# Weight-split routing by time to use, look-ahead cap in the retention projections, PSUM bank tags for the down-projection partial steps, and completion of the memory load between layers

A Trainium2 kernel in Tile, reviewed for correctness before it was run.

## The reference

~~~python
import jax
import jax.numpy as jnp
from jax import lax
import numpy as np
D_MODEL = 1024
BATCH = 1
SEQ = 512
DEPTH = 2
DEC_BATCH = 8
DEC_SEQ = 8
PAST_LEN = 2048
PAGE_SIZE = 128
RET_HEADS = 8
RET_DK = 64
RET_DV = 128
RET_CHUNK = 128
SWA_HEADS = 8
SWA_KV_HEADS = 2
SWA_GROUP = SWA_HEADS // SWA_KV_HEADS
SWA_HD = 64
WINDOW = 128
MEM_HEADS = 4
MEM_HD = 128
N_MEM = 256
D_FF = 4 * D_MODEL
ROPE_THETA = 10000.0
LN_EPS = 1e-5
GN_EPS = 1e-5
ALPHA = (2 * DEPTH) ** 0.25
BETA = (8 * DEPTH) ** -0.25
RET_QK_W = RET_HEADS * RET_DK
RET_V_W = RET_HEADS * RET_DV
SWA_Q_W = SWA_HEADS * SWA_HD
SWA_KV_W = SWA_KV_HEADS * SWA_HD
MEM_W = MEM_HEADS * MEM_HD
IN_WIDTHS = (RET_QK_W, RET_QK_W, RET_V_W, RET_V_W, SWA_Q_W, SWA_KV_W, SWA_KV_W, MEM_W, D_MODEL, D_MODEL, D_MODEL)
IN_IS_VALUE = (False, False, True, False, False, False, True, False, False, False, False)
IN_W = sum(IN_WIDTHS)
IN_OFFSETS = [int(o) for o in np.cumsum(IN_WIDTHS)[:-1]]
kernel_name = 'hybrid_retention_sinkswa_memxattn_step'
F32 = jnp.float32
def layer_norm(x, g, b):
    xf = x.astype(F32)
    mu = jnp.mean(xf, -1, keepdims=True)
    var = jnp.mean(jnp.square(xf - mu), -1, keepdims=True)
    return ((xf - mu) * lax.rsqrt(var + LN_EPS) * g.astype(F32) + b.astype(F32)).astype(x.dtype)
def rope(x, pos):
    half = x.shape[-1] // 2
    inv = jnp.power(ROPE_THETA, -jnp.arange(half, dtype=F32) / half)
    ang = pos.astype(F32)[:, None] * inv[None, :]
    cos = jnp.cos(ang)[:, None, :]
    sin = jnp.sin(ang)[:, None, :]
    xf = x.astype(F32)
    x1, x2 = xf[..., :half], xf[..., half:]
    return jnp.concatenate([x1 * cos - x2 * sin, x2 * cos + x1 * sin], -1).astype(x.dtype)
def ret_log_gamma():
    return jnp.log1p(-jnp.exp2(-5.0 - jnp.arange(RET_HEADS, dtype=F32)))
def retention_chunk(q, k, v, s0):
    L = q.shape[1]
    lg = ret_log_gamma()
    idx = jnp.arange(L, dtype=F32)
    diff = idx[:, None] - idx[None, :]
    decay = jnp.where(diff >= 0, jnp.exp(lg[:, None, None] * jnp.maximum(diff, 0.0)), 0.0)
    qf = q.astype(F32)
    kf = k.astype(F32) * (RET_DK ** -0.5)
    vf = v.astype(F32)
    s0 = s0.astype(F32)
    scores = jnp.einsum('bihd,bjhd->bhij', qf, kf) * decay
    o = jnp.einsum('bhij,bjhe->bihe', scores, vf)
    o = o + jnp.einsum('bihd,bhde->bihe', qf, s0) * jnp.exp(lg[None, :] * (idx[:, None] + 1.0))[None, :, :, None]
    w_end = jnp.exp(lg[None, :] * (L - 1.0 - idx[:, None]))
    s_new = jnp.exp(lg * L)[None, :, None, None] * s0 + jnp.einsum('bjhd,bjhe,jh->bhde', kf, vf, w_end)
    return o, s_new
def retention_prompt(q, k, v):
    B, S = q.shape[:2]
    n = S // RET_CHUNK
    def blocks(t):
        return jnp.moveaxis(t.reshape(B, n, RET_CHUNK, *t.shape[2:]), 1, 0)
    def step(s, qkv):
        o, s = retention_chunk(qkv[0], qkv[1], qkv[2], s)
        return s, o
    s0 = jnp.zeros((B, RET_HEADS, RET_DK, RET_DV), F32)
    s_end, o = lax.scan(step, s0, (blocks(q), blocks(k), blocks(v)))
    return jnp.moveaxis(o, 0, 1).reshape(B, S, RET_HEADS, RET_DV), s_end
def group_norm(o, g):
    mu = jnp.mean(o, -1, keepdims=True)
    var = jnp.mean(jnp.square(o - mu), -1, keepdims=True)
    return (o - mu) * lax.rsqrt(var + GN_EPS) * g.astype(F32)
def band_mask(tq, tk, off):
    i = jnp.arange(tq)[:, None]
    j = jnp.arange(tk)[None, :]
    return (j <= i + off) & (j > i + off - WINDOW)
def sink_window_attend(q, k, v, valid, sinks):
    s = jnp.einsum('bnqhgd,bnkhd->bnhgqk', q.astype(F32), k.astype(F32)) * (SWA_HD ** -0.5)
    s = jnp.where(valid[None, :, None, None], s, -jnp.inf)
    sink = jnp.broadcast_to(sinks.astype(F32).reshape(SWA_KV_HEADS, SWA_GROUP)[None, None, :, :, None, None],
                            s.shape[:-1] + (1,))
    p = jax.nn.softmax(jnp.concatenate([s, sink], -1), axis=-1)[..., :-1]
    return jnp.einsum('bnhgqk,bnkhd->bnqhgd', p, v.astype(F32))
def swa_prompt(q, k, v, sinks):
    B, S = q.shape[:2]
    n = S // WINDOW
    qb = q.reshape(B, n, WINDOW, SWA_KV_HEADS, SWA_GROUP, SWA_HD)
    kb = k.reshape(B, n, WINDOW, SWA_KV_HEADS, SWA_HD)
    vb = v.reshape(B, n, WINDOW, SWA_KV_HEADS, SWA_HD)
    def with_prev(t):
        prev = jnp.concatenate([jnp.zeros_like(t[:, :1]), t[:, :-1]], axis=1)
        return jnp.concatenate([prev, t], axis=2)
    j = jnp.arange(2 * WINDOW)
    not_pad = (jnp.arange(n)[:, None, None] > 0) | (j >= WINDOW)[None, None, :]
    valid = band_mask(WINDOW, 2 * WINDOW, WINDOW)[None] & not_pad
    o = sink_window_attend(qb, with_prev(kb), with_prev(vb), valid, sinks)
    return o.reshape(B, S, SWA_KV_HEADS, SWA_GROUP, SWA_HD)
def swa_sample(q, k_ctx, v_ctx, sinks):
    T = q.shape[1]
    lb = k_ctx.shape[1] - T
    valid = band_mask(T, lb + T, lb)[None]
    o = sink_window_attend(q[:, None], k_ctx[:, None], v_ctx[:, None], valid, sinks)
    return o[:, 0]
def mem_kv(mem, w):
    B, M, _ = mem.shape
    k, v = jnp.split(mem @ w, 2, axis=-1)
    return k.reshape(B, M, MEM_HEADS, MEM_HD), v.reshape(B, M, MEM_HEADS, MEM_HD)
def mem_attend(q, km, vm):
    s = jnp.einsum('bthd,bmhd->bhtm', q.astype(F32), km.astype(F32)) * (MEM_HD ** -0.5)
    p = jax.nn.softmax(s, axis=-1)
    return jnp.einsum('bhtm,bmhd->bthd', p, vm.astype(F32))
def in_proj(x, w_in, pos):
    B, T, _ = x.shape
    rq, rk, rv, rg, sq, sk, sv, mq, g_ret, g_swa, g_mem = jnp.split(x @ w_in, IN_OFFSETS, axis=-1)
    rq = rope(rq.reshape(B, T, RET_HEADS, RET_DK), pos)
    rk = rope(rk.reshape(B, T, RET_HEADS, RET_DK), pos)
    rv = rv.reshape(B, T, RET_HEADS, RET_DV)
    sq = rope(sq.reshape(B, T, SWA_HEADS, SWA_HD), pos).reshape(B, T, SWA_KV_HEADS, SWA_GROUP, SWA_HD)
    sk = rope(sk.reshape(B, T, SWA_KV_HEADS, SWA_HD), pos)
    sv = sv.reshape(B, T, SWA_KV_HEADS, SWA_HD)
    mq = mq.reshape(B, T, MEM_HEADS, MEM_HD)
    return rq, rk, rv, rg, sq, sk, sv, mq, g_ret, g_swa, g_mem
def finish_layer(x, ret_o, rg, g_ret, swa_o, g_swa, mem_o, g_mem,
                 gn_g, w_br_ret, w_br_swa, w_br_mem, w_out, ln1_g, ln1_b, w_up, w_down, ln2_g, ln2_b):
    B, T, _ = x.shape
    dt = x.dtype
    ret_b = (jax.nn.silu(rg.astype(F32)) * group_norm(ret_o, gn_g).reshape(B, T, RET_V_W)).astype(dt) @ w_br_ret
    swa_b = swa_o.reshape(B, T, SWA_Q_W).astype(dt) @ w_br_swa
    mem_b = mem_o.reshape(B, T, MEM_W).astype(dt) @ w_br_mem
    merged = jax.nn.sigmoid(g_ret) * ret_b + jax.nn.sigmoid(g_swa) * swa_b + jax.nn.sigmoid(g_mem) * mem_b
    x = layer_norm(ALPHA * x + merged @ w_out, ln1_g, ln1_b)
    h = jnp.square(jax.nn.relu(x @ w_up))
    return layer_norm(ALPHA * x + h @ w_down, ln2_g, ln2_b)
def setup_inputs(seed: int = 0) -> dict:
    key = jax.random.key(seed)
    ks = jax.random.split(key, 24)
    def nrm(k, shape, s=1.0):
        return jax.random.normal(k, shape, F32) * s
    buf = min(WINDOW, PAST_LEN)
    col_scale = jnp.asarray(np.concatenate(
        [np.full((w,), BETA if isv else 1.0, np.float32) for w, isv in zip(IN_WIDTHS, IN_IS_VALUE)]))
    mem_scale = jnp.asarray(np.concatenate([np.ones((MEM_W,), np.float32), np.full((MEM_W,), BETA, np.float32)]))
    return {
        'x_prompt': nrm(ks[0], (BATCH, SEQ, D_MODEL)),
        'x_sample': nrm(ks[1], (DEC_BATCH, DEC_SEQ, D_MODEL)),
        'state_ret': nrm(ks[2], (DEPTH, DEC_BATCH, RET_HEADS, RET_DK, RET_DV), 0.5),
        'cache_swa_k': nrm(ks[3], (DEPTH, DEC_BATCH, buf, SWA_KV_HEADS, SWA_HD)),
        'cache_swa_v': nrm(ks[4], (DEPTH, DEC_BATCH, buf, SWA_KV_HEADS, SWA_HD), BETA),
        'cache_mem_k': nrm(ks[5], (DEPTH, DEC_BATCH, N_MEM, MEM_HEADS, MEM_HD)),
        'cache_mem_v': nrm(ks[6], (DEPTH, DEC_BATCH, N_MEM, MEM_HEADS, MEM_HD), BETA),
        'mem_prompt': nrm(ks[7], (BATCH, N_MEM, D_MODEL)),
        'w_in': nrm(ks[8], (DEPTH, D_MODEL, IN_W), D_MODEL ** -0.5) * col_scale,
        'w_br_ret': nrm(ks[9], (DEPTH, RET_V_W, D_MODEL), RET_V_W ** -0.5 * BETA),
        'w_br_swa': nrm(ks[10], (DEPTH, SWA_Q_W, D_MODEL), SWA_Q_W ** -0.5 * BETA),
        'w_br_mem': nrm(ks[11], (DEPTH, MEM_W, D_MODEL), MEM_W ** -0.5 * BETA),
        'w_out': nrm(ks[12], (DEPTH, D_MODEL, D_MODEL), D_MODEL ** -0.5 * BETA),
        'w_mem_kv': nrm(ks[13], (DEPTH, D_MODEL, 2 * MEM_W), D_MODEL ** -0.5) * mem_scale,
        'attn_sinks': nrm(ks[14], (DEPTH, SWA_HEADS), 0.5),
        'ret_gn_g': 1.0 + nrm(ks[15], (DEPTH, RET_HEADS, RET_DV), 0.02),
        'ln1_g': 1.0 + nrm(ks[16], (DEPTH, D_MODEL), 0.02),
        'ln1_b': nrm(ks[17], (DEPTH, D_MODEL), 0.02),
        'w_up': nrm(ks[18], (DEPTH, D_MODEL, D_FF), D_MODEL ** -0.5),
        'w_down': nrm(ks[19], (DEPTH, D_FF, D_MODEL), D_FF ** -0.5 * BETA),
        'ln2_g': 1.0 + nrm(ks[20], (DEPTH, D_MODEL), 0.02),
        'ln2_b': nrm(ks[21], (DEPTH, D_MODEL), 0.02),
    }
def reference(x_prompt, x_sample, state_ret, cache_swa_k, cache_swa_v, cache_mem_k, cache_mem_v, mem_prompt,
              w_in, w_br_ret, w_br_swa, w_br_mem, w_out, w_mem_kv, attn_sinks, ret_gn_g,
              ln1_g, ln1_b, w_up, w_down, ln2_g, ln2_b):
    pos_p = jnp.arange(x_prompt.shape[1], dtype=jnp.int32)
    pos_s = PAST_LEN + jnp.arange(x_sample.shape[1], dtype=jnp.int32)
    xp, xs = x_prompt, x_sample
    ret_p, swk_p, swv_p, mk_p, mv_p = [], [], [], [], []
    ret_s, swk_s, swv_s = [], [], []
    for l in range(DEPTH):
        lw = (ret_gn_g[l], w_br_ret[l], w_br_swa[l], w_br_mem[l], w_out[l],
              ln1_g[l], ln1_b[l], w_up[l], w_down[l], ln2_g[l], ln2_b[l])
        rq, rk, rv, rg, sq, sk, sv, mq, g_r, g_s, g_m = in_proj(xp, w_in[l], pos_p)
        ret_o, s_p = retention_prompt(rq, rk, rv)
        swa_o = swa_prompt(sq, sk, sv, attn_sinks[l])
        mk, mv = mem_kv(mem_prompt, w_mem_kv[l])
        mem_o = mem_attend(mq, mk, mv)
        xp = finish_layer(xp, ret_o, rg, g_r, swa_o, g_s, mem_o, g_m, *lw)
        nbp = min(WINDOW, sk.shape[1])
        ret_p.append(s_p)
        swk_p.append(sk[:, -nbp:])
        swv_p.append(sv[:, -nbp:])
        mk_p.append(mk)
        mv_p.append(mv)
        rq, rk, rv, rg, sq, sk, sv, mq, g_r, g_s, g_m = in_proj(xs, w_in[l], pos_s)
        ret_o, s_s = retention_chunk(rq, rk, rv, state_ret[l])
        k_ctx = jnp.concatenate([cache_swa_k[l].astype(sk.dtype), sk], axis=1)
        v_ctx = jnp.concatenate([cache_swa_v[l].astype(sv.dtype), sv], axis=1)
        swa_o = swa_sample(sq, k_ctx, v_ctx, attn_sinks[l])
        mem_o = mem_attend(mq, cache_mem_k[l], cache_mem_v[l])
        xs = finish_layer(xs, ret_o, rg, g_r, swa_o, g_s, mem_o, g_m, *lw)
        nbs = min(WINDOW, k_ctx.shape[1])
        ret_s.append(s_s)
        swk_s.append(k_ctx[:, -nbs:])
        swv_s.append(v_ctx[:, -nbs:])
    return (xp, xs, jnp.stack(ret_p), jnp.stack(swk_p), jnp.stack(swv_p), jnp.stack(mk_p), jnp.stack(mv_p),
            jnp.stack(ret_s), jnp.stack(swk_s), jnp.stack(swv_s))
_drawn_inputs = setup_inputs
def setup_inputs(seed=0):
    import zlib
    import numpy as np
    out = dict(_drawn_inputs(seed))
    spreads = {}
    factors = {'cache_mem_k': 8.0,
     'cache_mem_v': 7.905,
     'w_br_swa': 3.853,
     'w_br_mem': 7.388,
     'attn_sinks': 26.405,
     'ret_gn_g': 31.846}
    for name, (base, spread) in spreads.items():
        noise = np.random.default_rng([zlib.crc32(name.encode()), seed]).standard_normal(out[name].shape)
        drawn = base * np.exp(spread * noise) if base else spread * noise
        out[name] = jnp.asarray(drawn.astype(out[name].dtype))
    for name, factor in factors.items():
        out[name] = (out[name] * factor).astype(out[name].dtype)
    return out
~~~

## The kernel before

This version passed the check below.

Parts that the change does not touch are left out, as marked.

~~~python
import numpy as np
import concourse.bass as bass
import concourse.bacc as bacc
import concourse.tile as tile
from concourse import mybir
from concourse.bass_utils import run_bass_kernel_spmd
F32 = mybir.dt.float32
F32R = mybir.dt.float32r
I32 = mybir.dt.int32
AF = mybir.ActivationFunctionType
ALU = mybir.AluOpType
AX = mybir.AxisListType
PSUM = bass.MemoryType.PSUM
DRAM = bass.MemoryType.DRAM
P = 128
D = 1024
SEQ = 512
DEPTH = 2
NB = 8
NT = 8
PAST = 2048
EPS = 1e-5
ALPHA = (2 * DEPTH) ** 0.25
NG = {"A": 288, "B": 288}
OFF = {"A": 0, "B": 288}
POFF = {"A": 32, "B": 0}
SOFF = {"A": 0, "B": 256}
TOK = SEQ + NB * NT
UNITS = 154
ORDER_DH = (0, 2, 1, 3)
SKEW_WO = 8
SKEW_UP = 8
LOOK = 24.0
EARLY = 0.4
EARLY_PE = -0.8
LEAD = 4.0
DN_SKEW = 7
START = 3
STEP = 2
CAP_M = 4
WARM = 8
XFROM = 5
N_T = 38
BLOCKS = 7
SHUF = [(i + 16) % 32 for i in range(32)]
NEG = -1.0e30
COLS = dict(zip(
    ("rq", "rk", "rv", "rg", "sq", "sk", "sv", "mq", "gr", "gs", "gm"),
    (0, 512, 1024, 2048, 3072, 3584, 3712, 3840, 4352, 5376, 6400)))
def head_perm():
    n = np.arange(64)
    q, r = n // 32, n % 32
# ... lines 53 to 55 left out
def unit_order():
# ... lines 57 to 60 left out
    for m in range(8):
        o += [("gr", m), ("br", m)]
    o += [("mq", m) for m in range(4)]
    for g, b in (("gs", "bs"), ("gm", "bm")):
        for i in range(4):
            o += [(g, 2 * i), (g, 2 * i + 1), (b, i)]
    o += [("wo", m) for m in range(8)]
    o += [("up", m) for m in range(8)] + [("dh", 0, j) for j in ORDER_DH]
    for q in range(2, 8):
        for j in range(2):
            o += [("ua", q, j), ("ub", q, j)]
            if q < 7:
                o += [("dh", q - 1, k) for k in ORDER_DH[2 * j:2 * j + 2]]
    o += [("dn", m) for m in range(8)]
    return o
def pack_weights(w_in, w_br_ret, w_br_swa, w_br_mem, w_out, w_mem_kv, w_up, w_down):
# ... lines 77 to 86 left out
    for l in range(DEPTH):
        wb_swa = w_br_swa[l][swa_rows]
        for u, key in enumerate(order):
# ... lines 90 to 96 left out
            elif k == "sk":
                v = full(w_in[l], COLS[k] + np.concatenate([perm, 64 + perm]))
            elif k in ("sv", "rg", "mq", "gr", "gs", "gm"):
                v = full(w_in[l], COLS[k] + m * P + np.arange(P))
            elif k == "rv":
# ... lines 102 to 110 left out
            elif k == "br":
                v = full(w_br_ret[l], m * P + np.arange(P))
            elif k == "bs":
                v = half(wb_swa, m)
            elif k == "bm":
                v = half(w_br_mem[l], m)
            elif k == "wo":
# ... lines 118 to 120 left out
            elif k in ("ua", "ub"):
# ... lines 122 to 124 left out
                v = np.concatenate([f[:, :4], g[:, 4:]], 1)
            elif k == "dh":
                rows = w_down[l][m * 512:(m + 1) * 512]
                v = np.concatenate([rows[:, (2 * key[2] + i) * P:(2 * key[2] + i + 1) * P].reshape(4, P, P).transpose(1, 0, 2)
# ... lines 129 to 133 left out
def make_consts():
# ... lines 135 to 138 left out
    pos = by_group(np.arange(SEQ), np.tile(PAST + np.arange(NT), NB)).astype(np.float32)
# ... lines 140 to 147 left out
    rope = np.stack([np.tile(cosT, (2, 1)), np.tile(sinT, (2, 1))], 1).astype(np.float32)
# ... lines 149 to 187 left out
    c["mm"] = np.tile(mm.reshape(1, 128).astype(np.float64), (P, 1))
# ... lines 189 to 231 left out
class Clock:
    HOP = 0.15
# ... lines 234 to 320 left out
class Filler:
# ... lines 322 to 332 left out
    def flush(self, upto=None):
        due = [x for x in self.late if upto is None or x[0] <= upto or self.ok(x[2])]
        self.late = [x for x in self.late if x not in due]
        for _, f, _ in due:
            f()
# ... lines 338 to 341 left out
    def advance(self, dt):
        self.t += dt
        busy = set()
        for rec in list(self.gens):
            if rec[2] in busy:
                continue
            busy.add(rec[2])
            while rec in self.gens and rec[2] < 5 and self.ok(rec[1]):
                self.step(rec)
        self.flush(self.t)
        if self.tick is not None:
            self.tick()
        te = self.clock.te
        if self.gens and self.gens[0][2] == 5 and self.ok(self.gens[0][1]) \
                and max(te["scalar"], te["vector"]) < self.clock.now + 0.3:
            self.step(self.gens[0])
    def step(self, rec):
# ... lines 359 to 363 left out
    def idle(self, gen):
        return all(rec[0] is not gen for rec in self.gens)
    def push(self, gen):
        self.step(next(rec for rec in self.gens if rec[0] is gen))
    def finish(self, gen):
        for rec in list(self.gens):
            while rec[0] is gen and rec in self.gens:
                self.step(rec)
    def drain(self):
# ... lines 373 to 380 left out
class Builder:
    def __init__(self, nc, tc, I, O, coff, pools):
# ... lines 383 to 393 left out
        self.item = {(k, b): i for i, (u, k, b) in enumerate(self.items)}
        self.use = plan(self.items)
        self.live = {}
        self.between = iter(())
        self.fill.tick = self.tick
    def tile(self, shape, dt=F32, tag="T", bufs=None):
# ... lines 400 to 402 left out
        return self.sb.tile(shape, dt, tag=tag, name=f"{tag}{self.n}", bufs=bufs)
    def dram(self, shape):
        self.n += 1
        return self.dr.tile(shape, F32, tag=f"d{self.n}", name=f"d{self.n}", bufs=1)
    def bank(self, tag):
        self.n += 1
        t = self.ps.tile([P, 512], F32, tag=tag, name=f"p{tag}{self.n}", bufs={"g": 3, "a": 5}[tag])
# ... lines 410 to 415 left out
    def u(self, n=288):
        return self.tile([P, 288], tag="u", bufs=7)[:, :n]
    def tt(self):
        return self.tile([P, 288], tag="t", bufs=4)
    def small(self, n, tag):
        return self.tile([P, n], tag=tag, bufs=2)
    def warm(self):
        self.qz = self.tile([P, 2, 320], tag="qz", bufs=1)
# ... lines 424 to 431 left out
    def consts(self):
        self.ones = self.tile([P, P], F32R, tag="ones", bufs=1)
# ... lines 434 to 437 left out
        self.cst = self.tile([P, w], tag="cst", bufs=1)
        self.rope = self.tile([P, 2, TOK], tag="rope", bufs=1)
        self.par = self.tile([P, DEPTH, 52], tag="par", bufs=1)
# ... lines 441 to 456 left out
        self.nc.vector.tensor_tensor(lo, src, hi.bitcast(F32), ALU.subtract)
    def fetch(self, u):
        self.raw[u] = self.tile([P, 8, P])
        self.nc.sync.dma_start(self.raw[u], self.I["wall"][u])
        if u >= XFROM:
            next(self.between, lambda: None)()
    def split(self, i):
        u, k, b = self.items[i]
        if b is not None:
            self.w[i] = self.block(u, b)
            self.live[i] = 1
            return
        raw = self.raw.pop(u)
        hi = self.tile([P, 8, P], F32R)
        lo = self.tile([P, 8, P], F32R)
        if u > 7 and (k[1] != "dh" or k[2] == 0):
            self.nc.scalar.copy(hi, raw)
            self.nc.scalar.activation(lo, raw, AF.Copy, scale=-1.0)
            self.nc.gpsimd.dma_start(lo, raw, accum_op=ALU.add)
        else:
            self.split_into(hi, lo, raw, True)
        self.w[i] = (hi, lo)
        self.live[i] = 2
    def block(self, u, b):
        V = self.nc.vector
        ra, rb = self.raw[u - 1], self.raw[u]
        if b == 1:
            sa, sb = self.tile([P, 8, P]), self.tile([P, 4, P], tag=("s", "rc")[u // 2 % 2], bufs=1)
            self.raw[u, "s"] = sa, sb
            V.tensor_tensor(sa.rearrange("p (e s) c -> p e s c", e=2), ra.rearrange("p (e s) c -> p e s c", e=2),
                            rb[:, 0:4].unsqueeze(1).to_broadcast([P, 2, 4, P]), ALU.add)
# ... lines 488 to 490 left out
        if b == 6:
            V.tensor_tensor(rb[:, 0:4], sb, rb[:, 4:8], ALU.add)
        src = (ra[:, 0:4], b and sb, b and sa[:, 0:4], b and sa[:, 4:8], rb[:, 4:8], ra[:, 4:8], rb[:, 0:4])[b] \
            if b else ra[:, 0:4]
        w = self.tile([P, 8, P], F32R)
# ... lines 496 to 500 left out
    def tick(self):
        n, i = len(self.use), self.split_next
        if i >= n or self.use[i] > self.fill.t + LOOK:
            return
        if sum(self.live.values()) + (2 if self.items[i][2] is None else 1) > 2 * self.cap:
            return
        c = self.clock
        u = self.items[i][0]
        urgent = self.use[i] < self.fill.t + LEAD
        if urgent or c.te["scalar"] < c.now + 0.3 and (u not in self.raw or c.ready((self.raw[u],)) < c.now):
            self.feed()
    def feed(self):
# ... lines 513 to 516 left out
        self.split_next += 1
    def run(self, steps, cap=3):
        self.cap = cap
        last = {}
# ... lines 521 to 523 left out
        for i, (units, fn, tick) in enumerate(steps):
            while units and self.split_next <= max(units):
                self.feed()
            fn()
# ... lines 528 to 530 left out
                    self.w.pop(u, None)
            if tick:
                self.fill.advance(tick)
    def gemm(self, ps, u, slots, xs, first=True):
        hi, lo = self.w[u]
        mm = self.nc.tensor.matmul
        n = len(slots)
        cols = ps.shape[1]
        for i, s in enumerate(slots):
            xh, xl = xs(i)
            mm(ps, lhsT=hi[:, s, :], rhs=xh, start=(first and i == 0), stop=False, skip_group_check=not first)
            mm(ps, lhsT=lo[:, s, :], rhs=xh, start=False, stop=False, skip_group_check=not first)
            mm(ps, lhsT=hi[:, s, :], rhs=xl, start=False, stop=(i == n - 1), skip_group_check=not first)
            if i % 2 and i < n - 1:
                self.fill.advance(6 * mm_us(cols))
    def mstep(self, u, g, X, evac, slots=range(8)):
        n = NG[g]
        def fn():
            ps = self.bank("g")[:, :n]
            self.gemm(ps, u, list(slots), lambda i: (X[g]["h"][i // 4][:, i % 4, :], X[g]["l"][i // 4][:, i % 4, :]))
            evac(g, ps)
        return ([u], fn, 6 * mm_us(n))
    def both(self, u, X, evac, slots=range(8)):
        return [self.mstep(u, g, X, evac, slots) for g in "AB"]
    def pair_steps(self, key, XT, evac):
        V, S = self.nc.vector, self.nc.scalar
        st = {}
        def step(b, fn):
            it = self.item[key, b]
            def go():
                z = fn()
                self.gemm(z[0], it, range(4), lambda i: XT[b](i), z[1])
                z[2]()
            return ([it], go, 6 * mm_us(288))
        def bank(k, tag):
            st[k] = self.bank(tag)[:, :288]
            return st[k]
        def sub(k, a, b):
            st[k] = self.u()
# ... lines 570 to 577 left out
        def e3():
            sub("o", st.pop("v7"), st["y"])
            evac(1, "B", st.pop("o"))
        def e4():
            evac(0, "A", st.pop("z"))
        def e5():
            sub("o", st["w"], st.pop("x"))
            evac(1, "A", st.pop("o"))
        def e6():
            sub("o", st.pop("y"), st.pop("w"))
            evac(0, "B", st.pop("o"))
        return [step(0, lambda: (bank("z", "g"), True, e0)), step(1, lambda: (bank("v", "g"), True, e1)),
                step(2, lambda: (bank("x", "a"), True, e2)), step(3, lambda: (bank("y", "a"), True, e3)),
                step(4, lambda: (st["z"], False, e4)), step(5, lambda: (st["x"], False, e5)),
                step(6, lambda: (st["y"], False, e6))]
    def sums(self, y, T):
        V, S = self.nc.vector, self.nc.scalar
        for h in range(2):
            q = slice(2 * h, 2 * h + 2)
            b11, b21, b12, b22 = y["A"][0][:, q], y["A"][1][:, q], y["B"][0][:, q], y["B"][1][:, q]
            r = [self.tile([P, 4, 288]) for _ in range(2)]
            t = [[self.tile([P, 4, 288], F32R) for _ in range(2)] for _ in range(2)]
# ... lines 600 to 609 left out
    def pair_tiles(self, dt=F32):
        return {g: self.tile([P, 4, NG[g]], dt) for g in "AB"}
    def feat_tiles(self, nt):
        r = {}
        for g in "AB":
            r[g] = {"h": [], "l": []}
            for k in "hl":
                for j in range(nt):
                    r[g][k].append(self.tile([P, 4, NG[g]], F32R))
        return r
    def load_x(self, X):
        sync = self.nc.sync
        raws = []
        def part(g, j):
            raw = self.tile([P, 4, NG[g]])
# ... lines 625 to 631 left out
        def split():
            for i in range(4):
# ... lines 634 to 638 left out
                h = self.tile([P, 4, NG[g]], F32R)
                lo = self.tile([P, 4, NG[g]], F32R)
# ... lines 641 to 645 left out
    def load_mem(self, M):
        M["h"] = [self.tile([P, 4, 256], F32R) for _ in range(2)]
        M["l"] = [self.tile([P, 4, 256], F32R) for _ in range(2)]
        raws = [self.tile([P, 4, 256]) for _ in range(2)]
# ... lines 650 to 654 left out
    def start(self):
        M = self.M = {}
        mem = [self.tile([P, 4, 256]) for _ in range(2)]
        M["h"] = [self.tile([P, 4, 256], F32R) for _ in range(2)]
        M["l"] = [self.tile([P, 4, 256], F32R) for _ in range(2)]
        raw = [self.tile([P, 8, P]) for _ in range(START)]
        for u in range(START):
            self.w[u] = (self.tile([P, 8, P], F32R), self.tile([P, 8, P], F32R))
# ... lines 663 to 678 left out
    def first(self, evac):
        M = self.M
        def fn():
            ps = [self.bank("g")[:, :256] for _ in range(START)]
            for k in range(0, 8, 2):
                for u in range(START):
# ... lines 685 to 691 left out
                    else:
                        evac(u, ps[u])
        return (list(range(START)), fn, 6 * mm_us(256))
    def rsqrt(self, out, v, n):
        V = self.nc.vector
        i = self.tile([P, n], I32, tag="gn", bufs=2)
        a = self.tile([P, n], F32, tag="gn", bufs=2)
# ... lines 699 to 704 left out
    def norm_ev(self, g, y, l, gi, eps, out, scale=None):
        nc = self.nc
        V, S, T, G = nc.vector, nc.scalar, nc.tensor, nc.gpsimd
# ... lines 708 to 711 left out
        def mean(ps, src):
            if out is None and g == "A":
                yield Pe((src,))
                T.matmul(ps, lhsT=self.ones.bitcast(F32), rhs=src, start=True, stop=True)
# ... lines 716 to 730 left out
        def half():
            c = st.pop("c")
            V.tensor_tensor(y[0], y[0], c.unsqueeze(1).to_broadcast([P, 4, n]), ALU.subtract)
            sq = self.tile([P, 4, n])
# ... lines 735 to 740 left out
        def last():
# ... lines 742 to 745 left out
            t = self.tile([P, 288], tag="ln", bufs=2)[:, :n]
# ... lines 747 to 754 left out
            r0 = self.tile([P, 288], tag="ln", bufs=2)[:, :n]
# ... lines 756 to 762 left out
            a = self.tile([P, 288], tag="ln", bufs=2)[:, :n]
# ... lines 764 to 786 left out
            if out is not None:
                out[g]["h"] += [self.tile([P, 4, n], F32R) for _ in range(2)]
                out[g]["l"] += [self.tile([P, 4, n], F32R) for _ in range(2)]
# ... lines 790 to 814 left out
        def ev(m, ps):
# ... lines 816 to 822 left out
            if m == 0:
                st["acc"] = self.tile([P, n], tag="acc" + g, bufs=1)
# ... lines 825 to 832 left out
            if m == 4:
                st["s2"] = self.tile([P, 512], tag={"A": "s", "B": "rc"}[g], bufs=1)[:, :n]
# ... lines 835 to 855 left out
    def rope_evac(self, ps, out, o, n):
        V = self.nc.vector
# ... lines 858 to 862 left out
    def retention(self, l, p, qk, rv, rvs, sg, GR):
        nc = self.nc
        V, S, T = nc.vector, nc.scalar, nc.tensor
# ... lines 866 to 868 left out
        rc = self.tile([P, 512], tag="rc", bufs=1)
        nc.gpsimd.dma_start(rc, self.I["rc"][p])
        s0 = self.tile([P, 2, 512])
# ... lines 872 to 878 left out
        v2 = self.tile([P, 2, 256], F32R)
        self.split_into(v2[:64, 0], v2[:64, 1], rvs)
        S.copy(v2[64:], v2[:64])
        vz = [self.tile([P, 2, 4, P], F32R) for _ in range(2)]
# ... lines 883 to 887 left out
        Pt = self.tile([P, 2, 4, P])
# ... lines 889 to 912 left out
        kq = self.tile([P, 2, 512])
# ... lines 914 to 917 left out
        ks = self.tile([64, 512])
# ... lines 919 to 922 left out
        kz = self.tile([P, 256], F32R)
# ... lines 924 to 944 left out
        s = self.tile([P, 4, P], tag="s", bufs=1)
# ... lines 946 to 994 left out
        gn = self.tile([P, 2, 4, P])
# ... lines 996 to 1007 left out
        wt = self.tile([P, 2, TOK])
# ... lines 1009 to 1028 left out
    def softmax_swa(self, sb, ng, sink):
        nc = self.nc
        V, S = nc.vector, nc.scalar
# ... lines 1032 to 1060 left out
    def swa_prompt(self, l, c, sq, sk, sv, SW):
        nc = self.nc
        V, S, T = nc.vector, nc.scalar, nc.tensor
# ... lines 1064 to 1070 left out
        sb = [self.tile([P, 4, w]) for _ in range(2)]
        if c:
            qs = self.tile([P, 2, 4, P], F32R)
            kt = self.tile([P, 2, 2, 256], F32R)
# ... lines 1075 to 1109 left out
        for kb in range(kb0, 2):
            pT[kb] = self.tile([P, 2, 512])
# ... lines 1112 to 1130 left out
    def swa_sample(self, l, sq, sk, svs, SW):
        nc = self.nc
        V, S, T = nc.vector, nc.scalar, nc.tensor
        ident = self.c("ident")
        kc = self.tile([P, 8, P])
        nc.gpsimd.dma_start(kc, self.I["swk"][l])
        vc = self.tile([P, 8, P])
        nc.gpsimd.dma_start(vc, self.I["swv"][l])
        sb = self.tile([P, 4, 160])
# ... lines 1140 to 1160 left out
        pc = self.tile([P, 4, P])
        pn = self.tile([64, 2, P])
# ... lines 1163 to 1174 left out
        for f in range(2):
# ... lines 1176 to 1186 left out
            o = po[:, 0:P].rearrange("p (b g t) -> p g b t", b=4, g=4)
            g = "AB"[f]
            cs = slice(SOFF[g], SOFF[g] + 32)
            hi = SW[g]["h"][0][:, :, cs].rearrange("p g (b t) -> p g b t", b=4)
            lo = SW[g]["l"][0][:, :, cs].rearrange("p g (b t) -> p g b t", b=4)
            yield from self.hi_lo(hi, lo, o)
    def mem_prompt(self, h, mq, mk, mv, ME):
        nc = self.nc
        V, S, T = nc.vector, nc.scalar, nc.tensor
# ... lines 1196 to 1199 left out
        q = self.tile([P, 2, 512], F32R)
        for i, g in enumerate("AB"):
            src, hi = mq[g][:, h, POFF[g]:POFF[g] + 256], q[:, 0, i * 256:(i + 1) * 256]
            self.rounded(hi, src)
            yield (hi,)
# ... lines 1205 to 1212 left out
        p = self.tile([P, 4, 256])
# ... lines 1214 to 1233 left out
        pT = [self.tile([P, 2, 512], F32R) for _ in range(2)]
# ... lines 1235 to 1242 left out
        for kb in range(2):
            for i, (a, b) in enumerate(((0, 0), (0, 1), (1, 0))):
                T.matmul(ps, lhsT=mv[b][:, kb, h * P:(h + 1) * P], rhs=pT[a][:, kb, :], start=(kb == 0 and i == 0),
                         stop=(kb == 1 and i == 2))
        yield (ps,)
        for i, g in enumerate("AB"):
            cs = slice(POFF[g], POFF[g] + 256)
            yield from self.hi_lo(ME[g]["h"][0][:, h, cs], ME[g]["l"][0][:, h, cs], ps[:, i * 256:(i + 1) * 256])
    def mem_load(self, name, l, b):
        t = self.tile([P, 4, 256] if name == "mck" else [P, 2, 512])
# ... lines 1253 to 1257 left out
    def mem_sample(self, kt, l, f, mq, ME):
        nc = self.nc
        V, S, T = nc.vector, nc.scalar, nc.tensor
        ident = self.c("ident")
        sc = 128.0 ** -0.5
        mm = self.c("mm").rearrange("p (b c) -> p b c", b=4)
        g = "AB"[f]
        cs = slice(SOFF[g], SOFF[g] + 32)
        qz = self.tile([P, 4, 4, 32])
        for b in range(4):
            V.tensor_tensor(qz[:, b], mq[g][:, :, cs],
                            mm[:, b].unsqueeze(1).to_broadcast([P, 4, 32]), ALU.mult)
        ps = self.bank("a")
# ... lines 1271 to 1291 left out
        pz = self.tile([P, 2, 4, P])
# ... lines 1293 to 1299 left out
        for b in range(4):
            yield Pe((vt[b], pz))
            for kb in range(2):
                for h in range(4):
                    T.matmul(po[h * 32:h * 32 + 32, 0:P], lhsT=pz[:, kb, b, h * 32:h * 32 + 32],
                             rhs=vt[b][:, kb, h * P:(h + 1) * P], start=(b == 0 and kb == 0),
                             stop=(b == 3 and kb == 1), tile_position=(0, h * 32))
            if b < 2:
                vt.append(self.mem_load("mcv", l, f * 4 + b + 2))
        o = self.u(P)
        yield (po,)
        V.tensor_scalar(o, po[:, 0:P], den, None, ALU.mult)
        yield Pe((o,))
        ps = self.bank("a")
        T.transpose(ps[:, 0:P], o, ident)
        yield (ps[:, 0:P],)
        yield from self.hi_lo(ME[g]["h"][0][:, :, cs], ME[g]["l"][0][:, :, cs],
                              ps[:, 0:P].rearrange("p (h c) -> p h c", h=4))
    def layer(self, l, X):
        nc = self.nc
        V, S, T = nc.vector, nc.scalar, nc.tensor
        ident = self.c("ident")
        uid = {k: self.item[(l,) + k, None] for k in unit_order() if k[0] not in ("ua", "ub")}
        M = self.M
        mk = self.tile([P, 4, 256])
        mv = self.tile([P, 2, 512])
        mkd = self.dram([P, 4, 256])
        mvd = self.dram([P, 2, 512])
        if l == 0:
            self.xs = self.dram([P, 8, TOK])
        steps = []
        def mk_ev(m, ps):
            S.copy(mk[:, m, :], ps)
        def mk_step(m):
            def fn():
                ps = self.bank("g")[:, :256]
                self.gemm(ps, uid["mk", m], list(range(8)),
                          lambda i: (M["h"][i // 4][:, i % 4, :], M["l"][i // 4][:, i % 4, :]))
                mk_ev(m, ps)
            return ([uid["mk", m]], fn, 6 * mm_us(256))
        if l == 0:
            steps.append(self.first(mk_ev))
        steps += [mk_step(m) for m in range(0 if l else START, 4)]
        mvps = {}
        def mv_step(i):
            def fn():
                if i == 0:
                    mvps[0], mvps[1] = self.bank("g"), self.bank("g")
                hi, lo = self.w[uid["mv", i]]
                hi = hi.rearrange("p (k a) c -> p k (a c)", k=2)
                lo = lo.rearrange("p (k a) c -> p k (a c)", k=2)
# ... lines 1351 to 1360 left out
                if i == 3:
# ... lines 1362 to 1365 left out
                    nc.gpsimd.dma_start(mkd, mk)
            return ([uid["mv", i]], fn, 6 * mm_us(512))
        steps += [mv_step(i) for i in range(4)]
        def mk_out():
            for kb in range(2):
# ... lines 1371 to 1374 left out
                t = self.tile([P, 512])
# ... lines 1376 to 1378 left out
        steps.append(([], lambda: self.fill.add(mk_out(), 2), 0.0))
        self.run(steps, CAP_M)
        GR = {g: {"h": [], "l": []} for g in "AB"}
        xs = self.tile([P, 8, P], F32R)
        def stack():
            for j in range(2):
                for i, k in enumerate("hl"):
                    for f, g in enumerate("AB"):
                        S.copy(xs[:, 4 * j:4 * j + 4, 64 * i + 32 * f:64 * i + 32 * f + 32],
                               X[g][k][j][:, :, SOFF[g]:SOFF[g] + 32])
        for p in range(4):
            if p % 2 == 0:
                for g in "AB":
                    for k in "hl":
                        GR[g][k].append(self.tile([P, 4, NG[g]], F32R))
            qk = self.tile([P, 2, TOK])
            rv = self.tile([P, 4, 256])
            rvs = self.tile([64, 256], tag="rvs", bufs=2)
            sg = self.tile([P, 2, TOK])
            steps = []
            def rope_ev(idx, qk=qk):
                def ev(g, ps):
                    self.rope_evac(ps, qk[:, idx, OFF[g]:OFF[g] + NG[g]], OFF[g], NG[g])
                return ev
            steps += self.both(uid["rk", p], X, rope_ev(1)) + self.both(uid["rq", p], X, rope_ev(0))
            if p == 0 and l:
                steps = [steps[i] for i in (0, 2, 1, 3)]
            if p == 0:
                steps = [self.lazy(s, self.before[g]) for s, g in zip(steps, "AABB" if l else "ABAB")]
            def rv_step(ts, p=p, rv=rv, rvs=rvs):
                us = [uid["rv", p, 0], uid["rv", p, 1]]
                def fn():
                    ps = self.bank("g")
# ... lines 1412 to 1433 left out
                        t = self.u(256)
                        S.copy(t[:64], ps[64:, :256])
                        V.tensor_tensor(rvs, ps[:64, :256], t[:64], ALU.add)
                return (us, fn, 0.0)
            if p == 0:
                steps.append(([], stack, 0.0))
            steps += [rv_step([0, 1]), rv_step([2, 3]), rv_step([4])]
            def rg_ev(e, sg=sg):
                def ev(g, ps):
                    t = self.tt()[:, :NG[g]]
                    S.activation(t, ps, AF.Tanh, scale=0.5)
                    V.scalar_tensor_tensor(sg[:, e, OFF[g]:OFF[g] + NG[g]], t, 1.0, ps, ALU.add, ALU.mult)
                return ev
            for e in range(2):
                steps += self.both(uid["rg", 2 * p + e], X, rg_ev(e))
            self.run(steps)
            self.fill.add(self.retention(l, p, qk, rv, rvs, sg, GR), 3)
        del xs
        steps = []
        skv = self.tile([P, TOK + 4 * P])
        sk = skv[:, 0:TOK]
        sv = skv[:, TOK:].rearrange("p (t c) -> p t c", t=4)
        svs = self.tile([64, P], tag="svs", bufs=1)
        sq = self.pair_tiles()
        def sv_ev(g, ps):
            n = NG[g]
            t = self.u(n)
            S.copy(t, ps)
            def gen():
                yield Pe((t,))
                pt = self.bank("a")
# ... lines 1465 to 1475 left out
        def sk_ev(g, ps):
            o = OFF[g]
            self.rope_evac(ps, sk[:, o:o + NG[g]], o, NG[g])
            if g == "B":
# ... lines 1480 to 1493 left out
                self.fill.add(gen(), 2)
        steps += self.both(uid["sv", 0], X, sv_ev) + self.both(uid["sk", 0], X, sk_ev)
        for m in range(4):
            def sq_ev(g, ps, m=m):
                self.rope_evac(ps, sq[g][:, m, :], OFF[g], NG[g])
            steps += self.both(uid["sq", m], X, sq_ev)
        self.run(steps)
        self.fill.drain()
        mg = [self.pair_tiles(), self.pair_tiles()]
        SW = self.feat_tiles(1)
# ... lines 1504 to 1507 left out
        def gate_ev(m):
            def ev(g, ps):
                t = self.tt()[:, :NG[g]]
                S.activation(t, ps, AF.Tanh, scale=0.5)
                ts[m, g] = t
            return ev
        def br_ev(m):
            def ev(g, ps):
                V.scalar_tensor_tensor(mg[m // 4][g][:, m % 4, :], ts.pop((m, g)), 1.0, ps, ALU.add, ALU.mult)
            return ev
        steps = []
        for m in range(8):
            steps += self.both(uid["gr", m], X, gate_ev(m)) + self.both(uid["br", m], GR, br_ev(m))
        self.run(steps, 3)
        del GR
        mk, mv = [], []
        def mem_parts():
            for parts, src in ((mk, mkd), (mv, mvd)):
                t = self.tile(src.shape)
                nc.scalar.dma_start(t, src)
                parts += [self.tile(src.shape, F32R) for _ in range(2)]
# ... lines 1529 to 1532 left out
        self.fill.add(mem_parts(), 2)
        mq = self.pair_tiles()
        steps = []
        for m in range(4):
            def mq_ev(g, ps, m=m):
                S.copy(mq[g][:, m, :], ps)
            steps += self.both(uid["mq", m], X, mq_ev)
        self.run(steps)
        self.fill.drain()
        ME = self.feat_tiles(1)
        mem = []
        for f in range(2):
            kt = []
            mem += [self.mem_prompt(2 * f, mq, mk, mv, ME), self.mem_ahead(kt, l, f),
                    self.mem_prompt(2 * f + 1, mq, mk, mv, ME), self.mem_sample(kt, l, f, mq, ME)]
        for gen in mem:
            self.fill.add(gen, 3)
        def add_ev(m, final=None):
            def ev(g, ps):
                w = self.u(NG[g])
                V.scalar_tensor_tensor(w, ts.pop((m, g)), 1.0, ps, ALU.add, ALU.mult)
# ... lines 1554 to 1556 left out
                else:
# ... lines 1558 to 1561 left out
                    self.fill.later(lambda: V.tensor_tensor(lo, w, h.bitcast(F32), ALU.subtract), 1.5, h)
            return ev
        steps = []
        for i in range(4):
            for m in (2 * i, 2 * i + 1):
                steps += self.both(uid["gs", m], X, gate_ev(m))
            for e in range(2):
                steps += self.both(uid["bs", i], SW, add_ev(2 * i + e), range(4 * e, 4 * e + 4))
        self.run(steps)
        del SW
        M2 = self.feat_tiles(2)
        y = {}
        def load_y():
            src = self.I["xT"] if l == 0 else self.xs
            for g in "AB":
                y[g] = [self.tile([P, 4, NG[g]]) for _ in range(2)]
# ... lines 1578 to 1580 left out
        for i in range(4):
            if i == 3:
                steps.append(([], load_y, 0.0))
            for m in (2 * i, 2 * i + 1):
                steps += self.both(uid["gm", m], X, gate_ev(m))
            if i == 0:
                steps.append(([], lambda: [self.fill.finish(gen) for gen in mem], 0.0))
            for e in range(2):
                steps += self.both(uid["bm", i], ME, add_ev(2 * i + e, M2), range(4 * e, 4 * e + 4))
        self.run(steps)
        del ME
        def skewed(keys, src, ev, skew, order="AB"):
            n = len(keys) - skew
            r = []
            for m in range(n):
                r += self.both(uid[keys[m]], src, ev(m))
            for g in order:
                r += [self.mstep(uid[keys[m]], g, src, ev(m)) for m in range(n, len(keys))]
            return r
        S.preload_act_table_set("natural_log_exp_and_others")
        X1 = {g: {"h": [], "l": []} for g in "AB"}
        n1 = {g: self.norm_ev(g, y[g], l, 0, 4 * EPS, X1, 2 * ALPHA) for g in "AB"}
        def wo_ev(m):
            def ev(g, ps):
                if (m, g) == (7, "B"):
                    self.fill.finish(n1["A"].st["last"])
                n1[g](m, ps)
            return ev
        self.run(skewed([("wo", m) for m in range(8)], M2, wo_ev, SKEW_WO), SKEW_WO + 1)
        del M2
        X2 = None if l == DEPTH - 1 else {g: {"h": [], "l": []} for g in "AB"}
        def up_ev(m, H):
            def ev(g, ps):
                r = self.u(NG[g]) if ps.space == PSUM else ps
                S.activation(r, ps, AF.Relu)
# ... lines 1616 to 1619 left out
                self.fill.later(lambda: self.nc.vector.tensor_tensor(lo, r, h.bitcast(F32), ALU.subtract),
                                4.0 if m % 8 < 6 else 1.5, h)
            return ev
        H = [self.feat_tiles(1), self.feat_tiles(1)]
        steps = []
        for m, g in [(m, g) for g in "AB" for m in range(SKEW_UP)] \
                + [(m, g) for m in range(SKEW_UP, 8) for g in "AB"]:
            steps.append(self.lazy(self.mstep(uid["up", m], g, X1, up_ev(m, H[m // 4])), lambda g=g: n1[g].st["last"]))
        self.run(steps, SKEW_UP)
        self.fill.drain()
        Ts = []
        tg = self.sums(y, Ts)
        def dh(q, k, src):
            def ev(m):
                def e(g, ps):
                    if q == 0:
                        while len(Ts) <= (m % 4) // 2 and not self.fill.idle(tg):
                            self.fill.push(tg)
                        yt = y[g][m // 4][:, m % 4, :]
                        V.scalar_tensor_tensor(yt, yt, ALPHA, ps, ALU.mult, ALU.add)
                    else:
                        yt = y[g][m // 4][:, m % 4, :]
                        V.tensor_tensor(yt, yt, ps, ALU.add)
                return e
            r = []
            for e in range(2):
                r += self.both(uid["dh", q, k], src, ev(2 * k + e), range(4 * e, 4 * e + 4))
            return r
        self.fill.add(tg, 2)
        steps = []
        for k in ORDER_DH:
            steps += dh(0, k, H[0])
        self.run(steps, 3)
        self.fill.finish(tg)
        del tg
        def part(g, j):
            return lambda i: (X1[g]["h"][j][:, i, :], X1[g]["l"][j][:, i, :])
        def tsum(a, b):
            return lambda i: tuple(Ts[i // 2][a][e][:, 2 * b + i % 2, :] for e in range(2))
        XT = [part("A", 0), tsum(1, 0), tsum(0, 1), tsum(0, 0), part("A", 1), tsum(1, 1), part("B", 1)]
        for k in "hl":
            X1["B"][k][0] = None
        H.pop(0)
        for q in range(2, 8):
            H.append(self.feat_tiles(1))
            steps = []
            for j in range(2):
# ... lines 1667 to 1669 left out
                if q < 7:
                    for k in ORDER_DH[2 * j:2 * j + 2]:
                        steps += dh(q - 1, k, H[0])
            self.run(steps, 3.5)
            if q < 7:
                H.pop(0)
            if 2 < q < 5:
                k = ("swk", "swv")[q - 3]
                nc.gpsimd.dma_start(self.O[k + "_c"][l], self.I[k + "_n"][l])
        del Ts, XT, X1
        H = {g: {k: [h[g][k][0] for h in H] for k in "hl"} for g in "AB"}
        if True:
            keys = [("dn", m) for m in range(8)]
            n2 = {g: self.norm_ev(g, y[g], l, 16, EPS, X2) for g in "AB"}
            if X2 is not None:
                self.M = {}
                self.fill.add(self.load_mem(self.M), 5)
            self.run(skewed(keys, H, lambda m: lambda g, ps: n2[g](m, ps), dn_skew(l), "AB" if X2 else "BA"),
                     7 if X2 else 8)
            self.before = {g: lambda g=g: n2[g].st["last"] for g in "AB"}
        return X2
    def lazy(self, step, gen):
        def fn():
            self.fill.finish(gen())
            step[1]()
        return (step[0], fn, step[2])
def kernel(**inputs):
    a = {k: np.asarray(v) for k, v in inputs.items()}
    perm = head_perm()
    inv_perm = np.argsort(perm)
    rope, rc, cst, coff = make_consts()
    x = by_group(a["x_prompt"][0], a["x_sample"].reshape(64, D))
# ... lines 1702 to 1734 left out
    I = {k: nc.dram_tensor("in_" + k, v.shape, F32, kind="ExternalInput").ap() for k, v in ar.items()}
    O = {k: nc.dram_tensor("out_" + k, s, F32, kind="ExternalOutput").ap() for k, s in outs.items()}
    with tile.TileContext(nc) as tc:
        with tc.tile_pool(name="sb", bufs=1) as sb, tc.tile_pool(name="ps", bufs=1, space=PSUM) as ps, \
                tc.tile_pool(name="dr", bufs=1, space=bass.MemoryType.DRAM) as dr:
            with tc.manual_schedule():
                B = Builder(nc, tc, I, O, coff, (sb, ps, dr))
# ... lines 1742 to 1744 left out
                X = {}
                x_ready = B.load_x(X)
                B.fill.add(x_ready, 2)
                B.before = {g: lambda: x_ready for g in "AB"}
                B.start()
                for l in range(DEPTH):
                    X = B.layer(l, X)
# ... lines 1752 to 1770 left out
~~~

## The change

The change decides per weight unit whether the low half is made by an accumulating DMA or by VectorE. The DMA route is kept for units whose planned use is more than `FAR` microseconds away, so its latency stays hidden. It lets the retention projections hold four split units instead of three, and it puts group B of the `dh` steps on the five-bank PSUM tag so evacuations of A and B overlap more. The second layer now explicitly completes the memory load it depends on before its first projection.

~~~diff
--- before.py
+++ after.py
@@ -33,8 +33,9 @@
 LOOK = 24.0
 EARLY = 0.4
 EARLY_PE = -0.8
 LEAD = 4.0
+FAR = 11.0
 DN_SKEW = 7
 START = 3
 STEP = 2
 CAP_M = 4
@@ -468,9 +469,9 @@
             return
         raw = self.raw.pop(u)
         hi = self.tile([P, 8, P], F32R)
         lo = self.tile([P, 8, P], F32R)
-        if u > 7 and (k[1] != "dh" or k[2] == 0):
+        if self.use[i] - self.fill.t > FAR and k[1] not in ("mq", "gs", "bs", "gm", "bm") and u > 15:
             self.nc.scalar.copy(hi, raw)
             self.nc.scalar.activation(lo, raw, AF.Copy, scale=-1.0)
             self.nc.gpsimd.dma_start(lo, raw, accum_op=ALU.add)
         else:
@@ -542,17 +543,17 @@
             mm(ps, lhsT=lo[:, s, :], rhs=xh, start=False, stop=False, skip_group_check=not first)
             mm(ps, lhsT=hi[:, s, :], rhs=xl, start=False, stop=(i == n - 1), skip_group_check=not first)
             if i % 2 and i < n - 1:
                 self.fill.advance(6 * mm_us(cols))
-    def mstep(self, u, g, X, evac, slots=range(8)):
+    def mstep(self, u, g, X, evac, slots=range(8), tag="g"):
         n = NG[g]
         def fn():
-            ps = self.bank("g")[:, :n]
+            ps = self.bank(tag)[:, :n]
             self.gemm(ps, u, list(slots), lambda i: (X[g]["h"][i // 4][:, i % 4, :], X[g]["l"][i // 4][:, i % 4, :]))
             evac(g, ps)
         return ([u], fn, 6 * mm_us(n))
-    def both(self, u, X, evac, slots=range(8)):
-        return [self.mstep(u, g, X, evac, slots) for g in "AB"]
+    def both(self, u, X, evac, slots=range(8), tags="gg"):
+        return [self.mstep(u, g, X, evac, slots, tag) for g, tag in zip("AB", tags)]
     def pair_steps(self, key, XT, evac):
         V, S = self.nc.vector, self.nc.scalar
         st = {}
         def step(b, fn):
@@ -1320,8 +1321,10 @@
         V, S, T = nc.vector, nc.scalar, nc.tensor
         ident = self.c("ident")
         uid = {k: self.item[(l,) + k, None] for k in unit_order() if k[0] not in ("ua", "ub")}
         M = self.M
+        if l:
+            self.fill.finish(self.memory)
         mk = self.tile([P, 4, 256])
         mv = self.tile([P, 2, 512])
         mkd = self.dram([P, 4, 256])
         mvd = self.dram([P, 2, 512])
@@ -1445,9 +1448,9 @@
                     V.scalar_tensor_tensor(sg[:, e, OFF[g]:OFF[g] + NG[g]], t, 1.0, ps, ALU.add, ALU.mult)
                 return ev
             for e in range(2):
                 steps += self.both(uid["rg", 2 * p + e], X, rg_ev(e))
-            self.run(steps)
+            self.run(steps, 4)
             self.fill.add(self.retention(l, p, qk, rv, rvs, sg, GR), 3)
         del xs
         steps = []
         skv = self.tile([P, TOK + 4 * P])
@@ -1642,9 +1645,9 @@
                         V.tensor_tensor(yt, yt, ps, ALU.add)
                 return e
             r = []
             for e in range(2):
-                r += self.both(uid["dh", q, k], src, ev(2 * k + e), range(4 * e, 4 * e + 4))
+                r += self.both(uid["dh", q, k], src, ev(2 * k + e), range(4 * e, 4 * e + 4), "ga")
             return r
         self.fill.add(tg, 2)
         steps = []
         for k in ORDER_DH:
@@ -1682,9 +1685,10 @@
             keys = [("dn", m) for m in range(8)]
             n2 = {g: self.norm_ev(g, y[g], l, 16, EPS, X2) for g in "AB"}
             if X2 is not None:
                 self.M = {}
-                self.fill.add(self.load_mem(self.M), 5)
+                self.memory = self.load_mem(self.M)
+                self.fill.add(self.memory, 5)
             self.run(skewed(keys, H, lambda m: lambda g, ps: n2[g](m, ps), dn_skew(l), "AB" if X2 else "BA"),
                      7 if X2 else 8)
             self.before = {g: lambda g=g: n2[g].st["last"] for g in "AB"}
         return X2
~~~

## The check

The check is the build for the chip, then a run in the instruction-level simulator with its race detector on. The run must end, and the outputs must be finite and agree with the reference within bounds. The ways it can end:

A. it passes
B. a data race: two accesses to the same memory (SBUF, PSUM or DRAM) that nothing orders, a PSUM bank conflict among them
C. a semaphore race: a wait that different increments can meet, or an increment or clear that is not ordered with a wait and can change what the wait sees
D. deadlock or hang: instructions wait on each other for ever, whether the build finds the cycle, the simulator stops, or the run times out
E. NaN or inf turns up in an output or on the way
F. wrong values: finite, but they differ from the reference by more than the check allows
G. a read of memory that was never written or still holds another tile's data, or an access out of bounds
H. the build refuses the kernel: no space, an operand or instruction that the hardware rules do not allow, or a check of the builder such as low-precision accumulation
I. the chip stops the program with an error

## The review, before the run

**T slots in the retention projections (least trust).** `self.run(steps, 4)` raises the bound in `tick` from 6 to 8 live split tiles, and the 38-slot tag is unchanged.
- Estimate while the p=3 projections run and retention p=2 is in flight: X 8, first GR set 4, `xs` 1, current `qk`/`rv`/`sg` 3, previous three 3, weights 8, raws about 3. That is 30.
- Eight slots remain for retention temporaries. Those shown are `s0`, `v2`, two `vz` and `Pt`, then `kq`, `ks`, `kz`, `gn`, `wt`. They are staged, and where they die lies in omitted lines.
- The second GR set takes its four slots only at first write, late in that generator, when the early temporaries should be gone.
- The next phase falls back to cap 3. It may start with 8 live split tiles, but `xs` is deleted and `skv` and `sq` are not yet written, so the carry-over should fit.
- The margin is small. An overflow would appear as a slot deadlock at build.

**Generator timing.** Moving near-use splits to VectorE changes the modelled clock, so generators may step later. Generators of one priority advance one at a time (`if rec[2] in busy: continue`), so two retentions should not both hold their temporaries. A lagging one would still pin its arguments. Six projection units per `p` leave considerable PE time to finish it.

**`dh` group B on tag `a`.** Fillers were drained before the `dh` steps, and `sums` appears to use SBUF tiles only.
- In `pair_steps` the banks `x` and `y` are popped in `e5` and `e6`, before the following `dh` steps run.
- Each `dh` bank is local to `fn` and read once by its evacuation. The live `a` count during `dh` is therefore one, and the pair's peak of two out of five does not grow.
- No accumulation group is open across another in the same bank. The PSUM page of the Trainium skill says a starting matmul clears the written-bits of its whole bank in the quadrants it writes. These are separate whole-bank tiles, so nothing is shared.

**`tags` plumbing.** `zip("AB", tags)` yields two steps as before. The `dh` call passes `"ga"` in the fifth position, after `slots`. `skewed` calls `mstep` with the default `"g"`.

**Weight split routing.** `k[1]` is the unit name, as in the old condition, and `self.use[i]` is already indexed this way in `tick`. Block items return earlier.
- Both branches write the whole of `hi` and `lo`.
- The DMA branch orders ScalarE write, GpSimd accumulate, then matmul through tile dependencies on `lo`. `raw` cannot be reused before that DMA completes.
- The Trainium skill's "DMA: Bandwidth & Descriptors" page warns that an accumulating DMA does not hold its destination bytes. Here nothing else touches `lo` in between.
- New `dh` units with q ≥ 1 can take the DMA branch. Their raws are popped once and are not shared with `block`, which uses the `ua`/`ub` raws.

**Numerics.** Both branches form raw minus rounded raw into float32r. The DMA branch already served most units in the passing version, so wrong values are unlikely.

**Memory load.** `M = self.M` binds the same dict that `self.load_mem(self.M)` fills, and `self.fill.finish(self.memory)` runs before the first `mk_step`. If the generator is already exhausted, `finish` finds no record and does nothing.
- `self.memory` is read only when `l` is nonzero, and layer 0 sets it because `X2` is not None there.
- An exhausted generator keeps no tile alive.
- Slots at that point: at most 14 prefetched weight tiles, 3 raws, X2 A 4, `y` B 2, M 4 and its raws 2. That is 29, plus a few temporaries. The layer-0 `H` tiles are gone.

**Queue order.** Under `manual_schedule` the data waits follow program order on every queue, so changing the engine of a split adds no backward data wait. The semaphores come from Tile.

Chances: A 0.75, B 0.03, C 0.01, D 0.10, E 0.01, F 0.03, G 0.02, H 0.04, I 0.01.

Forecast: A

## The result

The version passed the check.

## An earlier try

An earlier version of this change failed with a data race:

~~~text
RaceCondition: Single-core race (core 0)
READ(T1604_11498) without proper synchronization with prior op WRITE(T1644_11757) which is Activation instruction #798, but this READ is only synchronized with Activation instructions through #797.
Prior Instruction I-11759 : ACT TensorCopy wait:S[DMASW2_49]>=208 out=[dt.float32r@T1644_11757_set:[[1024, 128], [1, 1024]]] in=[dt.float32@T1600_11478_set:[[1024, 128], [1, 1024]]] 
Current Instruction I-11954 :  PE Matmult out=[dt.float32@pg1662_11933_set:[[512, 128], [1, 256]]] in=[dt.float32r@T1604_11498_set:[[1024, 128], [1, 256]], dt.float32r@T1625_11677_set+512:[[1024, 128], [1, 128]]] start_tensor_calc=False stop_tensor_calc=False tile_size=(128, 128) tile_position=(0, 0) 
~~~

From that version to this one:

~~~diff
--- before.py
+++ after.py
@@ -1316,18 +1316,20 @@
         yield (ps[:, 0:P],)
         yield from self.hi_lo(ME[g]["h"][0][:, :, cs], ME[g]["l"][0][:, :, cs],
                               ps[:, 0:P].rearrange("p (h c) -> p h c", h=4))
     def layer(self, l, X):
         nc = self.nc
         V, S, T = nc.vector, nc.scalar, nc.tensor
         ident = self.c("ident")
         uid = {k: self.item[(l,) + k, None] for k in unit_order() if k[0] not in ("ua", "ub")}
         M = self.M
+        if l:
+            self.fill.finish(self.memory)
         mk = self.tile([P, 4, 256])
         mv = self.tile([P, 2, 512])
         mkd = self.dram([P, 4, 256])
         mvd = self.dram([P, 2, 512])
         if l == 0:
             self.xs = self.dram([P, 8, TOK])
         steps = []
         def mk_ev(m, ps):
             S.copy(mk[:, m, :], ps)
@@ -1678,19 +1680,20 @@
                 k = ("swk", "swv")[q - 3]
                 nc.gpsimd.dma_start(self.O[k + "_c"][l], self.I[k + "_n"][l])
         del Ts, XT, X1
         H = {g: {k: [h[g][k][0] for h in H] for k in "hl"} for g in "AB"}
         if True:
             keys = [("dn", m) for m in range(8)]
             n2 = {g: self.norm_ev(g, y[g], l, 16, EPS, X2) for g in "AB"}
             if X2 is not None:
                 self.M = {}
-                self.fill.add(self.load_mem(self.M), 5)
+                self.memory = self.load_mem(self.M)
+                self.fill.add(self.memory, 5)
             self.run(skewed(keys, H, lambda m: lambda g, ps: n2[g](m, ps), dn_skew(l), "AB" if X2 else "BA"),
                      7 if X2 else 8)
             self.before = {g: lambda g=g: n2[g].st["last"] for g in "AB"}
         return X2
     def lazy(self, step, gen):
         def fn():
             self.fill.finish(gen())
             step[1]()
         return (step[0], fn, step[2])
~~~

## Which parts matter

Each of these was run through the same check:

- the change without its part at lines 472 to 472 (from `if u > 7 and (k[1] != "dh" or k[2] == 0):`) of the kernel before: passed the check

## Why

**The memory load between layers decides it.** Layer 0 hands `load_mem` to the filler with `self.fill.add(self.memory, 5)`. The priority-5 branch of `advance` steps it only when three things hold:
- it is first in the list: `self.gens[0][2] == 5`;
- its input is ready: `self.ok(self.gens[0][1])`;
- both engines look nearly free on the modelled clock: `max(te["scalar"], te["vector"]) < self.clock.now + 0.3`.

Nothing in that gate promises that the generator ends before layer 1 issues its `mk_step` matmuls on `M["h"]` and `M["l"]`. The version before the change had no such promise either, and passed. Its schedule evidently let the load finish in time.

The earlier try had the rest of the change without the `finish`, and it raced. A PE matmul read `T1604`, and the detector found no ordering against an ACT copy that had written `T1644` in the same bytes. The shapes fit an `mk_step`: a 256-column moving operand at row length 1024, and weights at offset 512, which is slot 4. By `M["h"][i // 4][:, i % 4, :]` that is the start of the second tile of a pair. These shapes would also fit the sample `rv` step with `xs`. What points to the memory operand is the repair, which touches only `load_mem`.

A tile gets its slot at its first write. If the matmul precedes that write in program order, the bytes still belong to another tile, and the read has no producer to wait for. This reading fits the message; the tool text does not print the slot history.

**What holds now.** `self.fill.finish(self.memory)` stands right after `M = self.M`. `finish` steps the generator until its record is gone. The stores it issues therefore precede every layer-1 `mk_step` in program order, and Tile sees an ordinary write-then-read. If the load is already done, the loop does nothing. The normalised input had this protection before: `self.before` and `lazy` finish its generator ahead of the first projections. Dropping the new line is the small slip that breaks this version, as the earlier try shows.

**Weight split routing.** The change with only line 472 restored to the old condition also passed. The routing is therefore not needed for correctness once `finish` is there. Both branches write all of `hi` and `lo`. In the DMA branch ScalarE puts minus `raw`, rounded to float32r, into `lo`, and GpSimd adds `raw` by `accum_op=ALU.add`. Tile orders both before the matmul through `lo`.

**Bank tags.** `"ga"` puts group B of each `dh` step into a tile of tag `a`. It is allocated and filled in one `fn`, then read by its evacuation. `pair_steps` keeps only `x` and `y` in that tag, out of five slots, and pops them in `e5` and `e6`. Had the two groups been open at once in one bank, a starting matmul would have cleared the other's written-bits; they are separate tiles.

**Slots.** `self.run(steps, 4)` allows 8 live split tiles in `tick` against 38 slots of tag `T`. Both passing runs include this cap, so the build finds no slot deadlock. The remaining margin was not measured.

**Not settled.**
- Which of `M["h"]` and `M["l"]` the race hit.
- Which edit delayed the load. The new routing sends some splits through the other branch and so may keep `te["vector"]` high. The earlier try with line 472 restored and no `finish` was not run.

## On a chip

No chip run is shown. The Trainium skill's "DMA: Bandwidth & Descriptors" page says an accumulating DMA reads its destination and writes it later with nothing holding the bytes in between; the code leaves `lo` to that DMA alone until Tile's wait, so no known loss follows, but the simulator pass does not measure it. The `FAR` and clock constants fix the instruction order at build, so chip timing that differs from the model should cost time rather than correctness; this rests on the code.

## The review in hindsight

The forecast was right. The step that decided it is "`self.fill.finish(self.memory)` runs before the first `mk_step`", together with the check that `M = self.M` is the dict which `load_mem` fills and that a finished generator makes the call a no-op.

One real flaw is the ranking. Under "Generator timing" the review saw that the new split routing "changes the modelled clock, so generators may step later", but followed that only to tiles a late generator pins. It did not ask which consumers read a generator's output with no `finish` before them. The priority-5 gate in `advance` is printed and by itself sets no limit on how far `load_mem` may lag. The earlier try lacked only that completion and raced, so the `finish` line carries the pass, while the review treated it as a late, minor item and placed the least trust in the `T` slots.

## What to carry to other kernels

When background work is issued by a modelled clock or an idle-engine test, every consumer of its results needs a guarantee that they are written before it in program order, such as an explicit completion call; a version that passes without one may pass only because of its present schedule. A change that only moves work between engines or raises a look-ahead cap can shift that schedule, so list the generators whose outputs are read later and find the `finish` or `drain` for each. Tile orders a read after a write only if the write was issued first.
